# A change to a kernel

A Trainium2 kernel in raw Bass. Each change is traced through the code before it is run; then its result is given, and at the end why.

## The inputs

From the reference program:

~~~python
D_MODEL = 1024
BATCH = 1
SEQ = 1024
DEPTH = 2
N_MEM = 256
EPS = 1e-6
CHUNK = 64
CONV_W = 4
GLA_HEADS = 4
GLA_DK = 64
GLA_DV = 128
GLA_KEY = GLA_HEADS * GLA_DK
GLA_VAL = GLA_HEADS * GLA_DV
GLA_GATE_RANK = 16
GLA_GATE_NORM = 16.0
LRU_WIDTH = D_MODEL // 2
LRU_BLOCKS = 4
LRU_BLOCK = LRU_WIDTH // LRU_BLOCKS
LRU_C = 8.0
AB_IN = 2 * GLA_KEY + 2 * GLA_VAL + GLA_GATE_RANK + 2 * LRU_WIDTH
AB_MIX = GLA_VAL + LRU_WIDTH
GDN_HEADS = 8
GDN_DK = 128
GDN_DV = 128
GDN_KEY = GDN_HEADS * GDN_DK
GDN_VAL = GDN_HEADS * GDN_DV
GDN_CONV_CH = 2 * GDN_KEY + GDN_VAL
GDN_IN = GDN_CONV_CH + GDN_VAL + 2 * GDN_HEADS
XA_HEADS = 4
XA_DH = D_MODEL // XA_HEADS
D_FF = 4 * D_MODEL
N_EVEN = (DEPTH + 1) // 2
N_ODD = DEPTH // 2
kernel_name = "hybrid_gla_rglru_gdn_memxattn_block"
F32 = jnp.float32
~~~

The reference program's inputs, by name, type and shape:

~~~text
x: float32 [1, 1024, 1024]
mem: float32 [1, 256, 1024]
mix_pre_g: float32 [2, 1024]
mix_post_g: float32 [2, 1024]
ab_w_in: float32 [1, 1024, 2576]
gla_gk_w2: float32 [1, 16, 256]
gla_gk_b: float32 [1, 256]
gla_norm_g: float32 [1, 128]
lru_conv_w: float32 [1, 4, 512]
lru_conv_b: float32 [1, 512]
lru_w_a: float32 [1, 4, 128, 128]
lru_b_a: float32 [1, 512]
lru_w_x: float32 [1, 4, 128, 128]
lru_b_x: float32 [1, 512]
lru_lambda: float32 [1, 512]
ab_w_out: float32 [1, 1024, 1024]
gdn_w_in: float32 [1, 1024, 4112]
gdn_conv_w: float32 [1, 4, 3072]
gdn_a_log: float32 [1, 8]
gdn_dt_bias: float32 [1, 8]
gdn_norm_g: float32 [1, 128]
gdn_w_out: float32 [1, 1024, 1024]
xa_pre_g: float32 [2, 1024]
xa_mem_g: float32 [2, 1024]
xa_post_g: float32 [2, 1024]
xa_w_q: float32 [2, 1024, 1024]
xa_w_kv: float32 [2, 1024, 2048]
xa_w_o: float32 [2, 1024, 1024]
mlp_pre_g: float32 [2, 1024]
mlp_post_g: float32 [2, 1024]
mlp_w1: float32 [2, 1024, 4096]
mlp_w2: float32 [2, 4096, 1024]
~~~

## The kernel

This version passes the check below. Parts that the changes do not touch are left out, as marked.

~~~python
from contextlib import ExitStack
import concourse.bass as bass
from concourse import mybir
F32 = mybir.dt.float32
F32R = mybir.dt.float32r
U8 = mybir.dt.uint8
ALU = mybir.AluOpType
ACT = mybir.ActivationFunctionType
AX_X = mybir.AxisListType.X
ds = bass.ds
P = 128
D = 1024
SEQ = 1024
KT = D // P
HALF = 512
N_MEM = 256
CH = 128
NCH = SEQ // CH
LEVELS = 7
# ... lines 20 to 34 left out
class Steps:
    AHEAD = 2
    def __init__(self, sem, names):
        self.sem, self.names, self.next = sem, names.split(), 0
    def credit(self, eng):
        self.eng = eng
        eng.sem_inc(self.sem, self.AHEAD * len(self.names))
    def at(self, name, i=0):
        return (i + self.AHEAD) * len(self.names) + (self.names.index(name) + 1)
    def done(self, ins, name, i=None):
        assert self.names[self.next] == name, (self.names[self.next], name)
        self.next = (self.next + 1) % len(self.names)
        ins.then_inc(self.sem, 1)
        if i is not None:
            self.eng.wait_ge(self.sem, self.at(name, i))
class Chain:
    def __init__(self, eng, sem):
        self.eng, self.sem, self.base, self.k = eng, sem, 0, 0
# ... lines 53 to 66 left out
        self.slot, self.prev, self.nth, self.after, self.lag = [], [], [], [], []
        self.at, self.by_hand = {}, set()
        self.ring, self.last, self.held, self.count = 0, {}, {}, {}
# ... lines 70 to 81 left out
        self.last[bank] = len(self.banks)
        self.banks.append((bank,))
        return len(self.banks) - 1
    def block(self, slot, lag=1):
# ... lines 86 to 89 left out
        self.count[slot] = self.count.get(slot, 0) + 1
# ... lines 91 to 94 left out
    def splits(self, u):
        return [n for n, p in enumerate(self.prev)
                if p is not None and self.after[p] + self.lag[p] == u and n not in self.by_hand]
def schedule():
    plan = Plan()
    def here(name):
        plan.at[name] = (len(plan.slot), len(plan.banks))
# ... lines 102 to 121 left out
    for layer in range(2):
# ... lines 123 to 127 left out
        plan.by_hand.update(range(len(plan.slot) - 4, len(plan.slot)))
# ... lines 129 to 143 left out
def build(nc, xT, memT, wstream, lru_w, gk_w2, pvec_in, consts_in, masks_in, outT):
    plan = schedule()
    NB = len(plan.slot)
    base = (nc.sbuf_base + 63) // 64 * 64
    with ExitStack() as ctx:
        def place(name, offset, shape, dt):
            return nc.alloc_sbuf_tensor_at(name, shape, dt, offset=base + offset)
        def sem(name):
            return ctx.enter_context(nc.semaphore(name))
        UNIT = SEQ * 4
        WORK = 130880
# ... lines 155 to 158 left out
        whi = [place(f"whi{s}", at, [P, D], F32R) for s, at in enumerate(at_slot)]
        wraw = [place(f"wraw{s}", at + UNIT, [P, D], F32) for s, at in enumerate(at_slot)]
        wlo = [place(f"wlo{s}", at + UNIT, [P, D], F32R) for s, at in enumerate(at_slot)]
        consts = place("consts", 122880, [P, 3 * P], F32)
        masks = place("masks", 124416, [P, 2 * LEVELS + 2, P], U8)
# ... lines 164 to 166 left out
        work = place("work", WORK, [P, 20, SEQ], F32)
# ... lines 168 to 174 left out
        DIAG, COMPACT, CAUSAL = LEVELS, LEVELS + 1, 2 * LEVELS + 1
        def flat(ap):
            return ap.rearrange("p a n -> p (a n)")
        def unit(t, n=1):
            return flat(work[:, t:t + n, :])
# ... lines 180 to 183 left out
        def tile(buf, t):
            return flat(buf[:, ds(t, 1), :])
# ... lines 186 to 191 left out
        E = [slice(e * HALF, (e + 1) * HALF) for e in range(2)]
        def uh(t, e):
            return unit(t)[:, E[e]]
        def hh(t, e):
            return hres[:, t, E[e]]
        def ph(t, hl, e):
            return act[:, t, hl, E[e]]
        def col(name, k=0):
            return pvec[:, ds(k + COL[name], 1)]
        def over(ap, n):
            return ap.unsqueeze(2).to_broadcast([P, ap.shape[1], n])
        def every(ap, n):
            return ap.unsqueeze(1).to_broadcast([P, n, ap.shape[1]])
        SQ, SSQ, RSTD = 16, 18, 19
        w_in = [sem(f"w_in{s}") for s in range(4)]
        w_hi = sem("w_hi")
        w_split = sem("w_split")
        unit_done = sem("unit_done")
        evac = sem("evac")
# ... lines 211 to 225 left out
            sem(f"xa_{k}") for k in ("scores", "transposed", "weighted", "max", "exp", "norm", "pt", "out"))
        hid_hi, hid_ready = sem("hid_hi"), sem("hid_ready")
        gate_ready = sem("gate_ready")
        lru_conv, lru_lam, lru_in = sem("lru_conv"), sem("lru_lam"), sem("lru_in")
# ... lines 230 to 235 stand in the diff
        gsel = Steps(sem("gla_select"), "q L0 L1 L2 L3")
        gstate = Steps(sem("gla_state"), "S")
        gev = Steps(sem("gla_evac"), "tr")
        gout = Steps(sem("gla_out"), "o")
# ... lines 240 to 250 left out
        inv = range(LEVELS - 1)
# ... lines 252 to 256 left out
        pact = [Steps(sem(f"gdn_prep_act{g}"), "kc eg E rk gt sq " + " ".join(f"q{n} t{n}" for n in inv) + " zd")
# ... lines 258 to 266 left out
        READY = {"mix0": 0, "out0": KT, "xq0": 2 * KT, "xo0": 4 * KT, "mlp0": 5 * KT, "mix1": 7 * KT, "xq1": 9 * KT,
# ... lines 268 to 274 left out
        def in_lin(first, *shape):
            n = 1
            for k in shape:
                n *= k
            names = "abc"[:len(shape)]
            return lin[:, first:first + n].rearrange(f"p ({' '.join(names)}) -> p {' '.join(names)}",
                                                     **dict(zip(names, shape)))
        W2, W4 = 2 * CH, 4 * CH
        gla = {
            "E": [in_lin(j * 9 * W2, 9, 2, CH) for j in range(2)],
            "QE": [in_lin(18 * W2 + j * W2, 2, CH) for j in range(2)],
            "AT": [in_lin(20 * W2 + j * W4, 4, CH) for j in range(2)],
            "ktok": in_lin(20 * W2 + 2 * W4, 2, CH),
            "vtok": in_lin(21 * W2 + 2 * W4, 4, CH),
            "S": in_lin(21 * W2 + 3 * W4, 4, P),
# ... lines 290 to 294 left out
        def halves(ap, level):
            half = CH >> (level + 1)
            v = ap.rearrange("p h (n s t) -> p h n s t", s=2, t=half)
            return v[:, :, :, 0, :], v[:, :, :, 1, :]
        T64 = [(slice(64 * t, 64 * t + 64), slice(64 * t, 64 * t + 64)) for t in range(2)]
# ... lines 300 to 307 left out
        def un(t, g):
            return unit(t)[:, E[g]]
        def gb(g, k):
            return bank(4 * g + k)
        def last_column(t, g):
            return hd(t, g)[:, :, CH - 1:CH].rearrange("p h o -> p (h o)")
        def upper(ap, lv):
            half = CH >> (lv + 1)
            return ap.rearrange("p h (n s t) -> p h n s t", s=2, t=half)[:, :, :, 1, :]
        def gdn_slots(link, slot, per):
            slot(None, None, None, (0, 0))
            slot((0, 0), None, None, (1, 0))
            slot((1, 0), None, (0, 0), (0, 1))
            def body(i):
                slot((0, i + 1), (0, i), (1, i), (1, i + 1))
                slot((1, i + 1), (1, i), (0, i + 1), (0, i + 2))
            link.loop(NCH - 2, per, body)
            slot((0, NCH - 1), (0, NCH - 2), (1, NCH - 2), (1, NCH - 1))
            slot((1, NCH - 1), (1, NCH - 2), (0, NCH - 1), None)
        block = ctx.enter_context(nc.Block())
        @block.sync
        def _(sp):
            def load(n, arrived=None):
                s = plan.slot[n]
                if plan.prev[n] is not None:
                    sp.wait_ge(unit_done, plan.after[plan.prev[n]] + 1)
                sp.dma_start(wraw[s][:], wstream[n]).then_inc(w_in[s], 16)
# ... lines 335 to 337 left out
            for layer in range(2):
                n1 = plan.at[f"mlp{layer}.1"][0]
                for n in range(n, n1):
                    if n == plan.at["out0"][0] + 3:
# ... lines 342 to 346 left out
                with sp.Fori(0, MLP_G - 1) as g:
                    for k in range(2 * MLP_T):
                        s = plan.slot[n1 + k]
                        sp.wait_ge(unit_done, per_u * g + (plan.after[plan.prev[n1 + k]] + 1))
                        sp.dma_start(wraw[s][:], wstream[ds(2 * MLP_T * g + (n1 + k), 1), :, :]
                                     .rearrange("b p n -> (b p) n")).then_inc(w_in[s], 16)
                n = n1 + 2 * MLP_T * (MLP_G - 1)
            for e in range(2):
                for t in range(KT):
                    sp.wait_ge(h_new, 80 + 8 * e + t + 1)
                    sp.dma_start(outT[:, t, E[e]], hh(t, e)).then_inc(out_done, 16)
            sp.wait_ge(out_done, 16 * 2 * KT)
        @block.gpsimd
        def _(pool):
            def gla_decays(c):
                tt = nc.gpsimd.tensor_tensor
                e, b = gla["E"][c % 2], work[:, 16:18, c * CH:(c + 1) * CH]
                pool.wait_ge(gpe.sem, gpe.at("L3", c - 2))
                for level in range(LEVELS):
                    b_lo, b_up = halves(b, level)
                    e_lo, e_up = halves(e[:, level], level)
                    ref = b_lo[:, :, :, b_lo.shape[3] - 1:b_lo.shape[3]].to_broadcast(list(b_lo.shape))
                    tt(e_lo, ref, b_lo, ALU.subtract)
                    last = tt(e_up, b_up, ref, ALU.subtract)
# ... lines 371 to 376 stand in the diff
                q, k = (work[:, t:t + 2, c * CH:(c + 1) * CH] for t in (12, 14))
                pool.wait_ge(gexp.sem, gexp.at("a", c))
                for level in range(LEVELS):
                    if level == 4:
                        pool.wait_ge(gexp.sem, gexp.at("b", c))
                    e_lo, e_up = halves(e[:, level], level)
                    tt(e_lo, e_lo, halves(k, level)[0], ALU.mult)
                    last = tt(e_up, e_up, halves(q, level)[1], ALU.mult)
                    if level == 3:
                        gpool.done(last, "a")
                gpool.done(tt(e[:, 7], e[:, 7], k, ALU.mult), "b")
            def gdn(p, g):
                pool.wait_ge(pact[g].sem, pact[g].at("E", p))
# ... lines 390 to 393 left out
                ppool[g].done(nc.gpsimd.tensor_tensor(hd(17, g), hd(7, g), over(last_column(6, g), P), ALU.mult), "kd")
            for g in range(2):
                ppool[g].credit(pool)
            gpool.credit(pool)
# ... lines 398 to 413 stand in the diff
        @block.scalar
        def _(eng):
            A = nc.scalar.activation
            link = Chain(eng, act_chain)
            count = {"sq": 0, "split": 0}
            def met():
                eng.sem_inc(act_waits, 1)
            def split_hi(n, arrived=0):
                assert n == count["split"], n
                count["split"] += 1
                s = plan.slot[n]
                eng.wait_ge(w_in[s], arrived + 16 * plan.nth[n])
                A(whi[s][:], wraw[s][:], ACT.Copy).then_inc(w_hi, 1)
            def splits(u, arrived=0):
                for n in plan.splits(u):
                    if n >= count["split"]:
                        split_hi(n, arrived)
# ... lines 431 to 439 left out
            def square(src, e, first):
                if first:
                    A(uh(SSQ, e), src, ACT.Square).then_inc(sq_done, 1)
                else:
                    eng.wait_ge(sq_used, count["sq"])
                    count["sq"] += 1
# ... lines 446 to 459 left out
            def pre_square(b, t, e):
# ... lines 461 to 463 left out
                else:
                    if t > 2:
                        eng.wait_ge(sq_used, count["sq"] - 1)
                    count["sq"] += 1
# ... lines 468 to 534 left out
            def attention(layer):
# ... lines 536 to 549 left out
                def result(i):
# ... lines 551 to 553 left out
                    A(act[:, 2 * h:2 * h + 2, 0, E[e]], work[:, 2 * h:2 * h + 2, E[e]], ACT.Copy).then_inc(hi_ready, 1)
# ... lines 555 to 587 left out
                ub = plan.at[f"xo{layer}b"][1]
                for k in range(4):
                    epilogue(ub + k, 4 + k, 0)
                after_groups(3 * layer + 1, ub + 4, "mlp_pre_g", KT * layer, plan.at[f"mlp{layer}.0"][1])
            def hidden(u, k, h0, g=0, per=0):
                t, e = k % 4, k // 4
                eng.wait_ge(evac, per * g + (u + k + 1))
                link(A(hidf[:, t, 1, E[e]], hidf[:, t, 1, E[e]], ACT.Square))
                A(hid[:, t, 0, E[e]], hidf[:, t, 1, E[e]], ACT.Copy).then_inc(hid_hi, 1)
            def mlp(layer):
# ... lines 598 to 618 left out
                count["split"] += 2 * MLP_T * (MLP_G - 3)
# ... lines 620 to 643 left out
            def mixer0():
                ua, ub = plan.at["mix0a"][1], plan.at["mix0b"][1]
                R, I = (lambda t: lin[:, t * SEQ:(t + 1) * SEQ]), (lambda t: lin[:, (4 + t) * SEQ:(5 + t) * SEQ])
# ... lines 647 to 676 left out
                splits(ub + 1)
                splits(ub + 2)
                for t in range(LRU_T):
                    if t == 2:
                        splits(ub + 3)
                    eng.wait_ge(lru_gain, t + 1)
# ... lines 683 to 695 stand in the diff
                    eng.wait_ge(gprep.sem, gprep.at("b", c))
                    gexp.done(A(e[:, 4:8], e[:, 4:8], ACT.Exp), "b")
                def token_major(c):
                    eng.wait_ge(gpe.sem, gpe.at("tr", c))
                    A(gla["ktok"], bank(5)[:, 0:2 * P].rearrange("p (h n) -> p h n", h=2), ACT.Copy)
                    gev.done(A(gla["vtok"], bank(4).rearrange("p (h n) -> p h n", h=4), ACT.Copy), "tr")
                def output(c):
                    eng.wait_ge(gfin.sem, gfin.at("o", c))
                    gout.done(A(work[:, 8:12, c * CH:(c + 1) * CH], bank(6).rearrange("p (h n) -> p h n", h=4), ACT.Copy),
                              "o")
                def gate(c):
                    t, e = c // 2, c % 2
                    eng.wait_ge(evac, ug + c + 1)
                    eng.wait_ge(sig_done, c)
# ... lines 710 to 733 stand in the diff
                for h in range(GLA_H):
                    A(unit(12 + h), unit(8 + h), ACT.Square).then_inc(o_sq, 1)
                for h in range(GLA_H):
                    eng.wait_ge(o_stat, h + 1)
                    A(unit(12 + h), bank(4 + 2 * (h % 2), 2), ACT.Ln, scale=1.0 / P, bias=eps_col).then_inc(o_ln, 1)
# ... lines 739 to 745 left out
                split_hi(plan.at["out0"][0] + 3)
                eng.wait_ge(act_ready, 2 * KT)
            def mixer1():
# ... lines 749 to 794 left out
                count["split"] += 4 * (GDN_H - 4)
# ... lines 796 to 799 left out
                def load(kind, g, c):
                    eng.dma_start(hd(kind, g), qkvz[kind, 4 * g:4 * g + 4, :, ds(c * CH, CH)].rearrange("h p n -> p h n")) \
                        .then_inc(loaded[g][kind], 16)
                def loads(g, p):
                    eng.wait_ge(pdve[g].sem, pdve[g].at("at", p - 1))
# ... lines 805 to 831 left out
                def decay(g, p):
                    pact[g].done(A(un(6, g), un(6, g), ACT.Exp), "E")
# ... lines 834 to 852 left out
                def level(g, p, n):
# ... lines 854 to 866 left out
                def slot(inverse, old, fin, prep):
# ... lines 868 to 942 left out
        def _(eng):
            V = nc.vector
            TT, TS, STT = V.tensor_tensor, V.tensor_scalar, V.scalar_tensor_tensor
            link = Chain(eng, dve_chain)
            count = {"sq": 0, "adds": 0, "normed": 0, "split": 0}
            def met():
                eng.sem_inc(dve_waits, 1)
            def split_lo(n, before=0):
                assert n == count["split"], n
                count["split"] += 1
                s = plan.slot[n]
                eng.wait_ge(w_hi, before + (n + 1))
                TT(wlo[s][:], wraw[s][:], whi[s][:].bitcast(F32), ALU.subtract).then_inc(w_split, 1)
            def splits(u, before=0):
                for n in plan.splits(u):
                    if n >= count["split"]:
                        split_lo(n, before)
            def add_square(e, first, src=None):
# ... lines 961 to 963 left out
                eng.wait_ge(sq_done, count["sq"])
                eng.wait_ge(sq_used, count["adds"])
                count["adds"] += 1
                TT(uh(SSQ, e), uh(SSQ, e), sq[:] if src is None else src, ALU.add).then_inc(sq_used, 1)
# ... lines 968 to 971 left out
            def chain(b, e, post, k0, pre, pre_k0, before):
# ... lines 973 to 978 left out
                def lo(t):
                    eng.wait_ge(hi_ready, READY[stage] + 8 * e + t + 1)
                    STT(out=ph(t, 1, e), in0=hh(t, e), scalar=col(pre, pre_k0 + t), in1=ph(t, 0, e).bitcast(F32),
                        op0=ALU.mult, op1=ALU.subtract).then_inc(act_ready, 1)
                normed(0)
                first = count["normed"]
                for t in range(KT):
# ... lines 986 to 989 left out
                    TT(hh(t, e), hh(t, e), uh(t, e), ALU.add).then_inc(h_new, 1)
# ... lines 991 to 997 left out
            def first_lo():
                link(V.memset(unit(SSQ), 0.0))
                for t in range(KT):
                    eng.wait_ge(hi_ready, t + 1)
                    STT(out=part(t, 1), in0=tile(hres, t), scalar=col("mix_pre_g", t), in1=part(t, 0).bitcast(F32),
                        op0=ALU.mult, op1=ALU.subtract).then_inc(act_ready, 1)
# ... lines 1004 to 1006 left out
                    TT(unit(SSQ), unit(SSQ), unit(SQ + t % 2), ALU.add).then_inc(first_used, 1)
# ... lines 1008 to 1032 left out
            def mem_norm_end(layer):
# ... lines 1034 to 1040 left out
                TT(memhl[:, 1, :], unit(8, 2), memhl[:, 0, :].bitcast(F32), ALU.subtract).then_inc(mem_ready, 1)
# ... lines 1042 to 1085 left out
            def attention(layer):
# ... lines 1087 to 1105 left out
                def normalise(i):
                    eng.wait_ge(xa_exp, k8 + i + 1)
                    link(V.reciprocal(rd, den))
                    TT(p4, p4, over(rd, N_MEM), ALU.mult).then_inc(xa_norm, 1)
                def output(i):
                    h, e = HEADS[i]
                    eng.wait_ge(xa_v, k8 + i + 1)
                    V.tensor_copy(work[:, 2 * h:2 * h + 2, E[e]], ps[:, 6:8, :]).then_inc(xa_o, 1)
                done = [0]
                def result_lo(i):
# ... lines 1116 to 1118 left out
                    TT(act[:, 2 * h:2 * h + 2, 1, E[e]], work[:, 2 * h:2 * h + 2, E[e]],
                       act[:, 2 * h:2 * h + 2, 0, E[e]].bitcast(F32), ALU.subtract).then_inc(act_ready, 1)
# ... lines 1121 to 1175 left out
                ub = plan.at[f"xo{layer}b"][1]
# ... lines 1177 to 1181 left out
            def mlp(layer):
# ... lines 1183 to 1189 left out
                def hidden_lo(k, h, g=0):
                    t, e = k % 4, k // 4
                    eng.wait_ge(hid_hi, 8 * g + (h + k + 1))
                    TT(hid[:, t, 1, E[e]], hidf[:, t, 1, E[e]], hid[:, t, 0, E[e]].bitcast(F32),
                       ALU.subtract).then_inc(hid_ready, 1)
                def total(u, k, g=0, per=0, first=False):
                    t, e = k % 8, k // 8
                    eng.wait_ge(unit_done, per * g + (u + 8 + k + 1))
                    if first:
                        V.tensor_copy(uh(t, e), out_of(u + 8 + k)).then_inc(evac, 1)
                    else:
                        TT(uh(t, e), uh(t, e), out_of(u + 8 + k), ALU.add).then_inc(evac, 1)
# ... lines 1202 to 1240 left out
                count["split"] += 2 * MLP_T * (MLP_G - 3)
# ... lines 1242 to 1269 left out
            def decay_rates():
# ... lines 1271 to 1274 left out
                link(TT(small[:, 288:292], small[:, 288:292], small[:, 292:296], ALU.add))
                TS(small[:, 300:304], small[:, 288:292], -LRU_C, None, ALU.mult)
                TS(small[:, 304:308], small[:, 288:292], LRU_C, None, ALU.mult).then_inc(lru_lam, 1)
            def mixer0():
                ua = plan.at["mix0a"][1]
                R, I = (lambda t: lin[:, t * SEQ:(t + 1) * SEQ]), (lambda t: lin[:, (4 + t) * SEQ:(5 + t) * SEQ])
                normalised(1)
                ub = plan.at["mix0b"][1]
# ... lines 1283 to 1299 left out
                for t in range(LRU_T):
                    eng.wait_ge(evac, ua + 9 + 2 * t + 2)
                    TT(I(t), I(t), unit(t), ALU.mult).then_inc(lru_in, 1)
                def gla_gate(hp):
# ... lines 1304 to 1309 left out
                    def scan(c):
                        b = gk[:, ds(c * CH, CH)]
                        V.tensor_tensor_scan(b, ones, b, 0.0, ALU.mult, ALU.add).then_inc(gk_cum, 1)
                    link.loop(NCH, 0, scan)
                def lru_gains(t):
                    eng.wait_ge(lru_decay, t + 1)
                    link(TT(unit(18), unit(t), unit(t), ALU.mult))
# ... lines 1317 to 1319 left out
                def lru_scan(t):
                    eng.wait_ge(lru_root, t + 1)
                    link(TT(I(t), I(t), R(t), ALU.mult))
                    link(V.tensor_tensor_scan(R(t), unit(t), I(t), 0.0, ALU.mult, ALU.add))
                    eng.wait_ge(gate_ready, t + 1)
                    TT(unit(t), R(t), unit(4 + t), ALU.mult).then_inc(lru_y, 1)
                eng.wait_ge(evac, ub)
                scaled(ub, unit(12), float(GLA_DK) ** -0.5)
                gla_gate(0)
                scaled(ub + 1, unit(13), float(GLA_DK) ** -0.5)
                gla_gate(1)
                for t in (0, 1):
                    scaled(ub + 2 + t, unit(14 + t))
                    lru_gains(2 * t)
                    lru_gains(2 * t + 1)
                for t in (0, 1):
                    scaled(ub + 4 + t, unit(8 + t))
# ... lines 1337 to 1351 stand in the diff
                    eng.wait_ge(gexp.sem, gexp.at("b", c))
                    eng.wait_ge(gfin.sem, gfin.at("o", c - 2))
                    gsel.done(TT(gla["QE"][c % 2], gla["E"][c % 2][:, 8], work[:, 12:14, c * CH:(c + 1) * CH], ALU.mult),
                              "q")
                def select(c, pair):
                    at4 = gla["AT"][c % 2].rearrange("p (a b) n -> p a b n", a=2)
                    eng.wait_ge(gpe.sem, gpe.at(f"L{pair}", c))
                    for lv in range(2):
                        mask = masks[:, 2 * pair + lv, :].unsqueeze(1).unsqueeze(1).to_broadcast([P, 2, 2, CH])
                        data = ps[:, 2 * (pair % 2):2 * (pair % 2) + 2, lv * W2:(lv + 1) * W2] \
                            .rearrange("p a (b n) -> p a b n", b=2)
                        copy = V.copy_predicated(at4, mask, data)
# ... lines 1364 to 1366 left out
                def state(c):
                    eng.wait_ge(gfin.sem, gfin.at("s", c))
                    for h in range(GLA_H):
                        par, hp = h % 2, h // 2
                        rows = slice(64 * par, 64 * par + 64)
                        s = gla["S"][rows, h, :]
                        last = STT(out=s, in0=s, scalar=gla["decay"][c % 4][rows, hp, :],
                                   in1=bank(5)[rows, W2 + hp * P:W2 + (hp + 1) * P], op0=ALU.mult, op1=ALU.add)
                    gstate.done(last, "S")
                def gate(c):
                    t, e = c // 2, c % 2
                    eng.wait_ge(unit_done, ug + c + 1)
                    TT(uh(4 + t, e), bank(7), uh(RSTD, e), ALU.mult).then_inc(evac, 1)
                def gated(c):
                    t, e = c // 2, c % 2
                    eng.wait_ge(sig_ready, c + 1)
# ... lines 1383 to 1406 stand in the diff
                    TT(part(t, 1), unit(t), part(t, 0).bitcast(F32), ALU.subtract).then_inc(act_ready, 1)
                for h in range(GLA_H):
                    eng.wait_ge(o_rstd, h + 1)
                    o = unit(8 + h)
                    link(STT(out=o, in0=o, scalar=col("gla_norm_g"), in1=unit(12 + h), op0=ALU.mult, op1=ALU.mult))
                    eng.wait_ge(sig_done, 2 * h + 2)
                    TT(o, o, unit(4 + h), ALU.mult).then_inc(o_n, 1)
                for h in range(GLA_H):
                    eng.wait_ge(hi_ready, n0 + LRU_T + h + 1)
                    TT(part(LRU_T + h, 1), unit(8 + h), part(LRU_T + h, 0).bitcast(F32), ALU.subtract) \
                        .then_inc(act_ready, 1)
                split_lo(plan.at["out0"][0] + 3)
            def mixer1():
                u, u0 = plan.at["mix1"][1], plan.at["mix1b"][1]
                def fresh(k):
                    splits(u + k)
                    eng.wait_ge(unit_done, u + k + 1)
                    TT(uh((0, 1, 10, 8)[k % 4], k // 4), out_of(u + k), uh(RSTD, k // 4), ALU.mult).then_inc(evac, 1)
# ... lines 1425 to 1436 left out
                def scaled(u, out, i=0):
                    splits(u, 4 * i)
                    eng.wait_ge(unit_done, 4 * i + (u + 1))
                    TT(out, out_of(u), unit(RSTD), ALU.mult).then_inc(evac, 1)
# ... lines 1441 to 1465 left out
                V.tensor_copy(grid(0, 16), heads_of(bank(4, 2))[:, :, 0:16]).then_inc(ba_copy, 1)
                eng.wait_ge(ba_copy, 1)
                dt = pvec[:, COL["gdn_dt_bias"]:COL["gdn_dt_bias"] + 8]
                TT(grid(128), grid(0, 16)[:, :, 8:16], every(dt, NCH), ALU.add).then_inc(ba_x, 1)
# ... lines 1470 to 1473 left out
                link(TT(grids[:, 320:384], grids[:, 320:384], grids[:, 128:192], ALU.add))
                link(TT(grid(320), grid(320), every(grids[:, 256:264], NCH), ALU.mult))
                TS(grids[:, 512:576], grids[:, 320:384], -1.0, None, ALU.mult).then_inc(ba_g, 1)
                link.loop(GDN_H - 3, 9, lambda i: body(2, i))
                count["split"] += 4 * (GDN_H - 4)
# ... lines 1479 to 1481 left out
                link(V.tensor_copy(small[:, 0:64], bank(6)[:, 0:64]))
                link(V.memset(unit(15), 0.0))
                link(V.memset(unit(13), 0.0))
                for r, at in T64:
                    copy = V.tensor_copy(own[r], ident[r, at])
# ... lines 1487 to 1491 left out
                def scalars(g, p):
                    return V.tensor_copy(small[:, 200 + 48 * g:208 + 48 * g].rearrange("p (f h) -> p f h", f=2),
                                         small[:, 0:128].rearrange("p (f n) -> p f n", f=2)[:, :, ds(p * GDN_H + 4 * g, 4)])
                def differences(g, p):
                    on_pool(ppool[g], "kd", p - 1)
                    on_pe(ppe[g], "grow", p)
                    link(TT(hd(6, g), over(gs[g]["g"], CH), heads_of(gb(g, 0)), ALU.subtract))
                    pdve[g].done(STT(out=un(6, g), in0=un(6, g), scalar=-1.0, in1=un(6, g), op0=ALU.mult, op1=ALU.min), "m")
                def identity(g, p):
                    on_act(pact[g], "zd", p - 1)
                    link(V.tensor_copy(Zc[:, 4 * g:4 * g + 4, :], every(own, 4)))
                def factors(g, p):
                    on_act(pact[g], "gt", p)
                    link(TT(gs[g]["brk"], gs[g]["bt"], gs[g]["rk"], ALU.mult))
                    link(STT(out=gs[g]["nb"], in0=gs[g]["brk"], scalar=-1.0, in1=gs[g]["rk"], op0=ALU.mult, op1=ALU.mult))
                    pdve[g].done(TT(gs[g]["nbeg"], gs[g]["nb"], gs[g]["egt"], ALU.mult), "sc")
                def values_(g, p):
                    on_pe(ppe[g], "vt", p)
                    pdve[g].done(TT(hd(9, g), heads_of(gb(g, 2)), over(gs[g]["brk"], P), ALU.mult), "vb")
# ... lines 1511 to 1516 left out
                def seed(g, p):
                    on_pe(ppe[g], "z", p)
                    met()
                    at = (LEVELS - 2) % 2 * 64
                    pairs = masks[:, COMPACT + (LEVELS - 2) // 2, at:at + 64]
                    pdve[g].done(V.copy_predicated(Zc[:, 4 * g:4 * g + 4, :], every(pairs, 4),
# ... lines 1523 to 1527 left out
                def level(g, p, n):
# ... lines 1529 to 1579 left out
                def slot(inverse, old, fin, prep):
# ... lines 1581 to 1651 left out
        def _(eng):
# ... lines 1653 to 1662 left out
            def units(pairs, e, rhs=of_act, kts=KT, first=0, width=HALF, ready=None, after=None, i=0, di=0):
                for kt in range(kts):
                    if ready:
                        eng.wait_ge(*ready(kt))
                    for n, u in pairs:
                        if kt == 0:
                            eng.wait_ge(w_split, 2 * MLP_T * i + (n + 1))
# ... lines 1670 to 1679 left out
            def both_halves(n, u, i=0):
                eng.wait_ge(w_split, 4 * i + (n + 1))
# ... lines 1682 to 1690 left out
            def first_pair(n, u):
                eng.wait_ge(w_split, n + 2)
# ... lines 1693 to 1860 left out
            def mixer0():
# ... lines 1862 to 1867 left out
                for t in range(LRU_T):
                    eng.wait_ge(lru_conv, t + 1)
                    for k in range(2):
# ... lines 1871 to 1873 left out
                        for half in range(2):
                            at = slice(half * HALF, (half + 1) * HALF)
                            last = mm(out_of(u)[:, at], w, unit(t)[:, at], start=True, stop=True)
                        last.then_inc(unit_done, 1)
                for hp in range(2):
                    u = ua + 9 + 2 * LRU_T + hp
                    eng.wait_ge(evac, plan.need[u] + 1)
                    for half in range(2):
                        at = slice(half * HALF, (half + 1) * HALF)
                        last = mm(out_of(u)[:, at], small[0:16, hp * P:(hp + 1) * P], unit(11)[0:16, at], start=True,
                                  stop=True)
                    last.then_inc(unit_done, 1)
                nb, ub = plan.at["mix0b"]
# ... lines 1887 to 1893 stand in the diff
                        eng.wait_ge(gpool.sem, gpool.at("a", c))
                        eng.wait_ge(gexp.sem, gexp.at("b", c))
                    if p == 2:
                        eng.wait_ge(gpool.sem, gpool.at("b", c))
                    eng.wait_ge(gsel.sem, gsel.at(f"L{(p + 2) % 4}", c if p >= 2 else c - 1))
                    for lv in range(2):
                        level = 2 * p + lv
                        for h in range(GLA_H):
                            par, hp = h % 2, h // 2
                            rows = slice(64 * par, 64 * par + 64)
                            lhs = e[rows, level, hp, :] if level < DIAG else work[rows, 14 + hp, at]
                            rhs = e[rows, level, hp, :] if level < DIAG else work[rows, 12 + hp, at]
                            to = lv * W2 + hp * CH
                            last = mm(ps[:, 2 * (p % 2) + par, to:to + CH], lhs, rhs, start=True, stop=True)
                    gpe.done(last, f"L{p}")
                def token_major(c):
                    eng.wait_ge(gev.sem, gev.at("tr", c - 1))
                    eng.wait_ge(gstate.sem, gstate.at("S", c - 1))
                    transposes(bank(5)[:, 0:W2].rearrange("p (h n) -> p h n", h=2), gla["E"][c % 2][:, 7], 2)
                    gpe.done(transposes(bank(4).rearrange("p (h n) -> p h n", h=4),
                                        work[:, 8:12, c * CH:(c + 1) * CH], 4), "tr")
                def output(c):
                    eng.wait_ge(gev.sem, gev.at("tr", c))
                    eng.wait_ge(gstate.sem, gstate.at("S", c - 1))
                    eng.wait_ge(gsel.sem, gsel.at("L3", c))
                    eng.wait_ge(gout.sem, gout.at("o", c - 1))
                    for h in range(GLA_H):
                        par, hp = h % 2, h // 2
                        o = bank(6)[:, h * CH:(h + 1) * CH]
                        mm(o, gla["S"][:, h, :], gla["QE"][c % 2][:, hp, :], start=True, stop=False)
                        last = mm(o, gla["vtok"][:, h, :], gla["AT"][c % 2][:, 2 * par + hp, :], start=False, stop=True)
                    gfin.done(last, "o")
                    for h in range(GLA_H):
                        par, hp = h % 2, h // 2
                        last = mm(ps[64 * par:64 * par + 64, 5, W2 + hp * P:W2 + (hp + 1) * P],
                                  gla["ktok"][:, hp, 64 * par:64 * par + 64], gla["vtok"][:, h, :], start=True,
                                  stop=True)
                    gfin.done(last, "s")
                def gate(c, kts):
                    n, u = ng + c // 2, ug + c
                    s = plan.slot[n]
                    if kts[0] == 0:
                        eng.wait_ge(w_split, n + 1)
                        if c:
                            eng.wait_ge(evac, plan.need[u] + 1)
                    for kt in kts:
                        for hl, xp in ((0, 0), (0, 1), (1, 0)):
                            last = mm(out_of(u), (wlo if hl else whi)[s][:, kt * P:(kt + 1) * P], act[:, kt, xp, E[c % 2]],
# ... lines 1942 to 1960 stand in the diff
                    if h >= 2:
                        eng.wait_ge(o_ln, h - 1)
                    for half in range(2):
                        at = slice(half * HALF, (half + 1) * HALF)
                        last = mm(bank(4 + 2 * (h % 2), 2)[:, at], ones, unit(12 + h)[:, at], start=True, stop=True)
                    last.then_inc(o_stat, 1)
            def mixer1():
# ... lines 1968 to 1983 left out
                K, R, M, AT, Z, S, VN, KD, QG = (heads(t) for t in (1, 9, 10, 11, 13, 15, 16, 17, 18))
# ... lines 1985 to 1992 left out
                def decays(g, p):
                    if isinstance(p, int) and p == 0:
                        eng.wait_ge(gdn_first, g + 1)
                    else:
                        on(fdve[g], "st", p - 1)
                    on(pdve[g], f"z{LEVELS - 2}", p - 1)
                    for k in range(4):
                        last = mm(gb(g, 0)[:, k * P:(k + 1) * P], gs[g]["g"][:, k:k + 1].to_broadcast([P, P]), ident,
                                  start=True, stop=True)
                    ppe[g].done(last, "grow")
# ... lines 2003 to 2026 left out
                def state_keys(g, c):
                    on(fdve[g], "s", c - 1)
                    on(odve[g], "o2", c - 1)
                    fpe[g].done(each(gb(g, 3), K, S, g), "ks")
                def new_values(g, c):
                    on(fdve[g], "r", c)
                    on(pact[g], "zd", c)
                    on(pdve[g], f"z{LEVELS - 2}", c)
                    on(odve[g], "res", c - 1)
                    fpe[g].done(each(gb(g, 3), Z, R, g), "vn")
                def state_update(g, c, more=True):
                    on(fact[g], "vn", c)
                    on(ppool[g], "kd", c)
                    if more:
                        on(pact[g], "eg", c + 1)
                    fpe[g].done(each(gb(g, 0), KD, VN, g), "su")
                def output(g, c, first):
                    on(fdve[g], "s", c - 1)
                    for h in H[g][first:first + 2]:
                        o = gb(g, 3)[:, (h % 4) * P:(h % 4 + 1) * P]
                        mm(o, QG[:, h, :], S[:, h, :], start=True, stop=False)
                        last = mm(o, AT[:, h, :], VN[:, h, :], start=False, stop=True)
# ... lines 2049 to 2055 left out
                def products(g, n):
                    lv = LEVELS - 2 - n
# ... lines 2058 to 2080 left out
                def level(g, p, n, between):
# ... lines 2082 to 2096 left out
                def slot(inverse, old, fin, prep):
# ... lines 2098 to 2162 left out
def host_arrays(x):
# ... lines 2164 to 2175 left out
    out0 = x["ab_w_out"][0]
# ... lines 2177 to 2204 left out
    for level in range(LEVELS):
# ... lines 2206 to 2231 left out
~~~

## The check

Each version is built for the chip and then run in the instruction-level simulator with its race detector on. The run must end, and the outputs must be finite and agree with the reference within bounds. A version can fail by a data race, a semaphore race, a deadlock, NaN or inf, wrong values, a read of memory that it has not written, or a refusal by the build. The simulator fills memory that was never written with NaN and refuses most reads of bytes that still belong to an earlier tile. The race detector takes semaphore waits and drains, with what follows from them, as order. Queue order serves between TensorE's matmuls and transposes, except in the row-tile case below; on another engine it does not order a compute instruction's write after an earlier compute instruction's read, whatever the distance. It also counts as data races, when nothing orders them, two engines on one PSUM bank and 32-partition quadrant, reads included; two matmuls from different row tiles of one tiling mode into one bank and quadrant; and two Pool instructions in which different Q7 cores both read or both write the same 16 partitions, the cores being counted from each operand's start partition. A wait on an engine's compute instruction covers its earlier compute instructions. Most reads of SBUF or PSUM bytes last written under another tensor's name are refused, padding included.

## Change 1, to the kernel above

~~~diff
--- before.py
+++ after.py
@@ -230,6 +230,7 @@
         lam_exp, lru_decay, lru_gain, lru_root, lru_y = (sem("lam_exp"), sem("lru_decay"), sem("lru_gain"),
                                                          sem("lru_root"), sem("lru_y"))
         gk_log, gk_part, gk_cum = sem("gk_log"), sem("gk_part"), sem("gk_cum")
+        gla_zero = sem("gla_zero")
         gprep = Steps(sem("gla_prep"), "a b")
         gpool = Steps(sem("gla_pool"), "a b")
         gexp = Steps(sem("gla_exp"), "a b")
@@ -371,6 +372,10 @@
                     if level == 3:
                         gprep.done(last, "a")
                 gprep.done(tt(e[:, 7], b[:, :, CH - 1:CH].to_broadcast([P, 2, CH]), b, ALU.subtract), "b")
+            def split_lo(n):
+                s = plan.slot[n]
+                pool.wait_ge(w_hi, n + 1)
+                nc.gpsimd.tensor_tensor(wlo[s][:], wraw[s][:], whi[s][:].bitcast(F32), ALU.subtract).then_inc(w_split, 1)
             def gla_operands(c):
                 tt = nc.gpsimd.tensor_tensor
                 e = gla["E"][c % 2]
@@ -398,16 +403,20 @@
             gprep.credit(pool)
             nc.gpsimd.memset(one_col, 1.0).then_inc(cols_set, 1)
             nc.gpsimd.memset(eps_col, EPS).then_inc(cols_set, 1)
-            pool.wait_ge(gk_cum, 2 * NCH)
             pool.wait_ge(lru_y, LRU_T)
-            gla_decays(0)
+            for buf in (*gla["AT"], gla["S"]):
+                nc.gpsimd.memset(buf, 0.0).then_inc(gla_zero, 1)
+            ng, no = plan.at["mix0g"][0], plan.at["out0"][0]
             pool.wait_ge(evac, plan.at["mix0b"][1] + 4)
+            pool.wait_ge(w_split, ng + 2)
             for c in range(NCH):
-                if c + 1 < NCH and c < 1:
-                    gla_decays(c + 1)
                 gla_operands(c)
                 if 1 <= c < NCH - 1:
                     gla_decays(c + 1)
+                if c in (2, 4):
+                    split_lo(ng + 1 + c // 2)
+            for n in range(3):
+                split_lo(no + n)
             with pool.Fori(0, NCH) as p:
                 for g in range(2):
                     gdn(p, g)
@@ -683,13 +692,17 @@
                     A(R(t), R(t), ACT.Sqrt).then_inc(lru_root, 1)
                 splits(ub + 4)
                 splits(ub + 5)
+                splits(ub + 6)
+                splits(ub + 7)
                 nc.scalar.preload_act_table_set("natural_log_exp_and_others")
                 eng.wait_ge(lru_y, LRU_T)
                 ug = plan.at["mix0g"][1]
-                def decays(c):
-                    e, at = gla["E"][c % 2], slice(c * CH, (c + 1) * CH)
+                def decays_a(c):
+                    e = gla["E"][c % 2]
                     eng.wait_ge(gprep.sem, gprep.at("a", c))
                     gexp.done(A(e[:, 0:4], e[:, 0:4], ACT.Exp), "a")
+                def decays_b(c):
+                    e, at = gla["E"][c % 2], slice(c * CH, (c + 1) * CH)
                     eng.wait_ge(gsel.sem, gsel.at("q", c - 2))
                     A(e[:, 8], work[:, 16:18, at], ACT.Exp)
                     A(gla["decay"][c % 4], work[:, 16:18, (c + 1) * CH - 1:(c + 1) * CH], ACT.Exp)
@@ -710,24 +723,24 @@
                     link(A(gla["sig"], uh(4 + t, e), ACT.Exp, scale=-1.0))
                     link(A(gla["sig"], gla["sig"], ACT.Ln, bias=one_col))
                     A(gla["sig"], gla["sig"], ACT.Exp, scale=-1.0).then_inc(sig_ready, 1)
-                decays(0)
-                splits(ub + 6)
-                decays(1)
-                splits(ub + 7)
-                splits(ub + 8)
+                for c in range(2):
+                    decays_a(c)
+                    decays_b(c)
                 for c in range(NCH + 1):
+                    if 1 <= c < NCH - 1:
+                        decays_a(c + 1)
+                    if c < NCH:
+                        gate(c)
+                    if 1 <= c < NCH - 1:
+                        decays_b(c + 1)
                     if c:
                         output(c - 1)
                     if c < NCH:
                         token_major(c)
-                    if c:
-                        gate(c - 1)
-                        if c < NCH:
-                            splits(ug + c)
-                    if c + 2 < NCH:
-                        decays(c + 2)
-                for n in range(3):
-                    split_hi(plan.at["out0"][0] + n)
+                    if c in (0, 2):
+                        splits(ug + c)
+                    if c >= 5 and c < NCH:
+                        split_hi(plan.at["out0"][0] + c - 5)
                 eng.wait_ge(gstate.sem, gstate.at("S", NCH - 1))
                 eng.dma_start(hres[:], xT).then_inc(x_in, 16)
                 eng.wait_ge(gout.sem, gout.at("o", NCH - 1))
@@ -1337,15 +1350,25 @@
                     lru_scan(2 * t)
                     lru_scan(2 * t + 1)
                 eng.wait_ge(lru_y, LRU_T)
-                for buf in (*gla["AT"], gla["S"]):
-                    link(V.memset(buf, 0.0))
+                eng.wait_ge(gk_cum, 2 * NCH)
+                def first_decays(c):
+                    e, b = gla["E"][c % 2], work[:, 16:18, c * CH:(c + 1) * CH]
+                    for level in range(LEVELS):
+                        b_lo, b_up = halves(b, level)
+                        e_lo, e_up = halves(e[:, level], level)
+                        ref = b_lo[:, :, :, b_lo.shape[3] - 1:b_lo.shape[3]].to_broadcast(list(b_lo.shape))
+                        TT(e_lo, ref, b_lo, ALU.subtract)
+                        last = TT(e_up, b_up, ref, ALU.subtract)
+                        if level == 3:
+                            gprep.done(last, "a")
+                    gprep.done(TT(e[:, 7], b[:, :, CH - 1:CH].to_broadcast([P, 2, CH]), b, ALU.subtract), "b")
+                for c in range(2):
+                    first_decays(c)
+                    splits(ub + 6 + c)
                 for t in (2, 3):
                     evacuate(ub + 4 + t, unit(8 + t))
-                splits(ub + 6)
-                splits(ub + 7)
-                splits(ub + 8)
-                eng.wait_ge(gk_cum, 2 * NCH)
                 eng.wait_ge(evac, ub + 8)
+                eng.wait_ge(gla_zero, 3)
                 n0 = KT
                 ug = plan.at["mix0g"][1]
                 def decayed_queries(c):
@@ -1383,24 +1406,17 @@
                     TT(uh(4 + t, e), uh(4 + t, e), gla["sig"], ALU.mult).then_inc(sig_done, 1)
                 for c in range(NCH + 1):
                     if c < NCH:
+                        gate(c)
                         decayed_queries(c)
                         select(c, 0)
-                    if c:
-                        gate(c - 1)
-                    if c < NCH:
                         select(c, 1)
                     if c:
                         state(c - 1)
-                        if c < NCH:
-                            splits(ug + c)
                     if c < NCH:
                         select(c, 2)
-                    if c:
-                        gated(c - 1)
-                    if c < NCH:
+                        gated(c)
                         select(c, 3)
-                for n in range(3):
-                    split_lo(plan.at["out0"][0] + n)
+                count["split"] = plan.at["out0"][0] + 3
                 for t in range(LRU_T):
                     V.tensor_copy(part(t, 0), unit(t)).then_inc(hi_ready, 1)
                     eng.wait_ge(hi_ready, n0 + t + 1)
@@ -1887,7 +1903,6 @@
                 for k in range(8):
                     both_halves(nb + k, ub + k)
                 ng, ug = plan.at["mix0g"]
-                eng.wait_ge(evac, ub + 8)
                 def pair(c, p):
                     e, at = gla["E"][c % 2], slice(c * CH, (c + 1) * CH)
                     if p == 0:
@@ -1942,19 +1957,25 @@
                                       start=kt == hl == xp == 0, stop=kt == KT - 1 and hl == 1)
                     if kts[-1] == KT - 1:
                         last.then_inc(unit_done, 1)
+                gate(0, range(KT))
+                eng.wait_ge(evac, ub + 8)
                 for c in range(NCH + 1):
+                    more = c + 1 < NCH
                     if c < NCH:
                         pair(c, 0)
                         pair(c, 1)
-                        gate(c, (0, 1))
+                        if more:
+                            gate(c + 1, (0, 1))
                     if c:
                         output(c - 1)
                     if c < NCH:
                         pair(c, 2)
-                        gate(c, (2, 3))
+                        if more:
+                            gate(c + 1, (2, 3))
                         token_major(c)
                         pair(c, 3)
-                        gate(c, (4, 5, 6, 7))
+                        if more:
+                            gate(c + 1, (4, 5, 6, 7))
                 eng.wait_ge(gstate.sem, gstate.at("S", NCH - 1))
                 for h in range(GLA_H):
                     eng.wait_ge(o_sq, h + 1)
~~~

### Trace

1. Hunks in order.
 - New semaphore `gla_zero`.
 - Pool gains `split_lo`, which writes `wlo[s]` and increments `w_split`.
 - Pool drops its `gk_cum` wait and the first decays. It gains memsets of AT and S, a wait on `w_split` at ng+2, and splits of ng+2, ng+3 and no..no+2.
 - ACT: `splits(ub+6)` and `splits(ub+7)` move up; decays split into a/b; gate(c) runs one trip earlier; `split_hi(no..no+2)` runs at c=5..7.
 - DVE: memsets leave, `first_decays` for chunks 0 and 1 enters with `gprep` increments, `splits(ub+8)` leaves, and a `gla_zero` wait enters.
 - DVE loop: gate(c)/gated(c) run in trip c; the splits in the loop and after it leave; `count["split"]` is set to no+3.
 - PE: gate(0) precedes the `evac` wait of ub+8; gate(c+1) is spread over trip c.

2. Which blocks do the splits name? The slot plan is partly left out. With three slots rotating, `splits(ub+6)` is ng, `splits(ub+7)` is ng+1, `splits(ug)` (=ub+8) is ng+2. Block ng ends at ug+1, so `splits(ug+2)` is ng+3. The ACT then meets `split_hi(no)` with count = no, and Pool's `ng + 1 + c // 2` gives ng+2 at c=2 and ng+3 at c=4. DVE keeps ng and ng+1. The counts agree with the asserts.

3. `gprep` now has two incrementers. Credit is 4 by Pool, so `at("a",0)` = 5 and `at("b",1)` = 8. DVE supplies 5..8. Pool's first increment, 9, is in `gla_decays(2)`, after `gla_operands(1)`, which waits on `gexp` b of chunk 1; ACT gave that after `gprep` reached 8. The credit precedes the `cols_set` memsets, and ACT uses those columns for values DVE consumed long before; the lines of that wait are left out. The name cycle is whole on each side (six pairs on Pool, two on DVE), so the assert holds.

4. Does Pool still have the scans ordered without `gk_cum`? `gla_decays(2)` reads work 16:18. Its chain is gexp, ACT, gprep, DVE, and DVE waits `gk_cum` at 2*NCH before `first_decays`. Closed. For the E buffers themselves, DVE waits `lru_y`, as Pool did, before overwriting the lin bytes.

5. Memsets: AT covers columns 5120..6143 of lin, S 6912..7423, disjoint from E (0..4607). Pool waits `lru_y` first. DVE waits `gla_zero` 3 before `select` and `state`; PE reads S only after `gsel` L3 of chunk 0. Closed.

6. gate(0) on PE has no `evac` wait, since `if c:` skips it. Is bank 7 still being read? It waits `w_split` at ng+1, which is DVE's `splits(ub+6)`, after `scaled(ub+4)` and `scaled(ub+5)` in DVE order but before the evacuations of ub+6 and ub+7. With two pairs of banks in rotation (banks 0 to 3) and 9+8+2 = 19 units before ub, starting from unit 0, ub+4 and ub+6 take banks 2, 3 and ub+7 takes banks 0, 1, so none of them takes bank 7. The bank-plan lines are left out; on this count the bank is free.

7. Trips for deadlock.
 - Trip 0: DVE gate(0) waits ug+1, which PE gave before the loop; ACT gate(0) follows, then DVE gated(0).
 - Trip 3: PE gate(4) needs `w_split` ng+3, given by Pool after `gla_operands(2)` and `gla_decays(3)`, which need no PE work later than L3 of chunk 1. ACT `decays_a(4)` waits on Pool's `gla_decays(4)`, which needs L3 of chunk 2. No cycle.
 - Trip 5: gate(6) needs ng+4, given by Pool at c=4; its raw load waits on units ug and ug+1, both done by the end of trip 0.
 - Trip 7: `more` is false; ACT `split_hi(no+2)` needs ug+7 done, which PE gave in trip 6.
 - Early ACT `splits(ub+7)` needs the load after ub+6, whose split nb+6 DVE does in `scaled(ub+4)`, needing no later ACT work. Closed.

8. Buffers of ACT: `decays_b(c+1)` overwrites `decay[(c+1)%4]`, last read by state(c-3); it waits `gsel` q of chunk c-1, after that in DVE order. Slot 7 of E is read by PE's transposes before L3 of the same chunk. Closed. The `sig` buffer is guarded both ways by `sig_ready` and `sig_done`.

9. `w_split` has DVE and Pool as incrementers. First handover: DVE takes it to ng+2, and Pool waits `w_split` at ng+2 before its first split. That side is ordered. Pool then makes ng+3, ng+4 (= no), then no+1, no+2, no+3.

10. Second handover: DVE, after the loop, runs `split_lo(plan.at["out0"][0] + 3)`, raising the semaphore once more. What orders it after Pool's three? It waits `eng.wait_ge(w_hi, before + (n + 1))`, no+4, which ACT gives from `split_hi(no+3)`. ACT waits for `w_in`, not for Pool. Neighbouring DVE waits are `hi_ready`, `o_rstd` and `sig_done`, all fed by ACT and PE. PE between gate(7) and the out0 units waits `gstate`, `o_sq`, `o_ln`, none from Pool's splits. `count["split"] = no+3` is build-time bookkeeping and emits nothing.

11. Who waits on these values? PE's `units` does `eng.wait_ge(w_split, ... + (n + 1))` for the out0 blocks: no+1, no+2, no+3, no+4. If Pool stood at no, DVE's increment alone would bring no+1 and PE would read `wlo` of block no unsplit. So the waits for no+1..no+3 can be met by Pool's increment or DVE's. In time Pool is likely far ahead, because DVE has the normalisation of four heads first, but no semaphore says so. Could the left-out load lines of no+3 add the order? They would have to wait on a Pool split; nothing printed does.

12. Pool's new operation reads fp32 SBUF operands and writes `wlo` in F32R, no PSUM; the Trainium skill bars Pool only from PSUM there. In-place bytes of `wraw` and `wlo` are read by ACT before `w_hi`, so no race.

13. Weighing: the chunk pipeline, `gprep` and the first `w_split` handover close. The hand-back of `w_split` from Pool to DVE before out0 has no printed order, and PE's out0 waits can be met by either engine's increment. The values would likely come out right in the run, so the forecast is a report of a semaphore race; the remaining doubt is the left-out lines around block no+3.

Verdict before the run: it fails with a semaphore race (chance of passing: 33 in 100).

### Result

The version failed with a semaphore race.

~~~text
SemaphoreRace: DVE (I-4246) increments semaphore 105:w_split from 24 to 25 and is not ordered after PE (I-8922)'s wait for it >= 22, which can be met by Pool (I-842) (incremented it to 22) and also by this update: on hardware the wait may pass after either.
~~~

## Trying a fix

Step 10 found this fault, and step 11 its effect on PE's waits. Block `no` is 21: PE's wait for 22 is `no+1`, Pool (I-842) raised `w_split` to 22, and DVE's `split_lo` of block 24 raises it from 24 to 25. DVE must first wait for Pool's third increment.

~~~diff
--- before.py
+++ after.py
@@ -1432,4 +1432,5 @@
                     TT(part(LRU_T + h, 1), unit(8 + h), part(LRU_T + h, 0).bitcast(F32), ALU.subtract) \
                         .then_inc(act_ready, 1)
+                eng.wait_ge(w_split, plan.at["out0"][0] + 3)
                 split_lo(plan.at["out0"][0] + 3)
             def mixer1():
~~~

The wait for 24 puts DVE's increment to 25 after all increments that PE's waits for 22 to 24 count. Pool needs only `w_hi` up to 24 and chunk work finished earlier, all given by ACT and PE without this DVE split, so no cycle arises. The remaining risk is a second fault that the first hid, such as the `gprep` credit or a left-out use of the block slots, though the run had already passed the chunk loop. Chance of passing: 86 in 100.

The patched version passed the check.

The run confirms that the patch cures the race: DVE's last split in `mixer0` now follows Pool's three splits, and no second fault appeared, in the simulator only, since the patched version was not run on a chip. The `gprep` handover and the block slots, which the forecast left in doubt, raised no report. The patch gives up the overlap of that DVE split with Pool's three; the moved splits themselves stay. Not all that Pool needs is given by ACT and PE, as the try says: Pool also waits for `lru_y` and for `w_split` at `ng + 2`, which DVE gives, but DVE does so before the added wait, so no cycle arises.

## Why change 1 failed

An increment that a wait did not count, but that could meet it in place of one it counted, is safe only when it is ordered after that wait, or after the increments that the wait counted. Before the change DVE made all the `w_split` increments, in one queue, which gave this order. On a chip, the Trainium skill's overview says, engines run in parallel and synchronize only through semaphores, so PE could read an unsplit `wlo`. Pool is likely ahead in time (not run).

The trace in hindsight. The forecast of a semaphore race was right; steps 9 to 11 decided it. Step 10 is false in "all fed by ACT and PE": `sig_done` is incremented by DVE's own `gated`, and `hi_ready` also by DVE's `V.tensor_copy(part(t, 0), unit(t))`. The conclusion stands, since neither carries Pool's last three splits. Its list of PE's waits after gate(7) is also short: gate(7) now ends in trip 6, so trips 7 and 8 still wait on `gpool`, `gexp`, `gsel`, `gev` and `gout`; Pool's `gpool` increments there precede those splits too. Step 11's doubt about the load of block `no`+3 is settled: no such order existed. Steps 2 and 6 rested on left-out slot and bank plans; the patched version keeps those lines and passed, so their conclusions hold, for the simulator only. The trace named no second fault, and none showed.

To carry over. When part of a counted run of increments moves to another engine, check each handover, the hand-back included: the next incrementer's update must be ordered after the waits that do not count it, or after the increments that those waits count. Waiting for the other engine's last value is one way to do this; a build-time counter orders nothing.
